# A change to a kernel

A Trainium2 kernel in raw Bass. Each change is traced through the code before it is run; then its result is given, and at the end why.

## The inputs

From the reference program:

~~~python
D_MODEL = 1024
BATCH = 1
SEQ = 1024
DEPTH = 1
DEC_BATCH = 1
DEC_SEQ = 32
PAST_LEN = 512
CHUNK = 64
D_PLE = 256
D_MIX = D_MODEL
D_A = D_MIX // 4
H_A = 4
GMLP_CHUNK = 128
D_B = D_MIX // 4
CONV_W = 3
D_C = D_MIX // 2
H_C = 4
DV_C = D_C // H_C
DK_C = DV_C // 2
GATE_RANK = 16
GATE_TAU = 16.0
D_FF = 2816
EPS = 1e-6
SPLIT_SIZES = (D_A, D_A, D_B, D_B, D_B, H_C * DK_C, H_C * DK_C, D_C, D_C, GATE_RANK)
P_TOT = sum(SPLIT_SIZES)
SPLIT_IDX = tuple(int(s) for s in np.cumsum(SPLIT_SIZES)[:-1])
kernel_name = "hybrid_streaming_gmlp_conv_gla_step"
_drawn_inputs = setup_inputs
def setup_inputs(seed: int = 0) -> dict:
    key = jax.random.key(seed)
    ks = jax.random.split(key, 32)
    def nrm(k, shape, scale=1.0):
        return jax.random.normal(k, shape, jnp.float32) * scale
    def gain(k, shape):
        return 1.0 + 0.05 * jax.random.normal(k, shape, jnp.float32)
    return {
        "x_prompt": nrm(ks[0], (BATCH, SEQ, D_MODEL)),
        "x_sample": nrm(ks[1], (DEC_BATCH, DEC_SEQ, D_MODEL)),
        "p_prompt": nrm(ks[2], (DEPTH, BATCH, SEQ, D_PLE)),
        "p_sample": nrm(ks[3], (DEPTH, DEC_BATCH, DEC_SEQ, D_PLE)),
        "state_conv": nrm(ks[4], (DEPTH, DEC_BATCH, CONV_W - 1, D_B)),
        "state_gla": nrm(ks[5], (DEPTH, DEC_BATCH, H_C, DK_C, DV_C), 0.5),
        "norm_ffn1": gain(ks[6], (DEPTH, D_MODEL)),
        "w_ffn1_gate": nrm(ks[7], (DEPTH, D_MODEL, D_FF), D_MODEL ** -0.5),
        "w_ffn1_up": nrm(ks[8], (DEPTH, D_MODEL, D_FF), D_MODEL ** -0.5),
        "w_ffn1_down": nrm(ks[9], (DEPTH, D_FF, D_MODEL), D_FF ** -0.5),
        "norm_mix": gain(ks[10], (DEPTH, D_MODEL)),
        "w_in": nrm(ks[11], (DEPTH, D_MODEL, P_TOT), D_MODEL ** -0.5),
        "w_s": nrm(ks[12], (DEPTH, H_A, GMLP_CHUNK, GMLP_CHUNK), GMLP_CHUNK ** -0.5),
        "b_s": 1.0 + 0.01 * jax.random.normal(ks[13], (DEPTH, H_A, GMLP_CHUNK), jnp.float32),
        "conv_w": nrm(ks[14], (DEPTH, CONV_W, D_B), CONV_W ** -0.5),
        "w_gate2": nrm(ks[15], (DEPTH, GATE_RANK, H_C * DK_C), GATE_RANK ** -0.5),
        "b_gate2": nrm(ks[16], (DEPTH, H_C * DK_C), 0.1),
        "gla_norm": gain(ks[17], (DEPTH, D_C)),
        "w_o": nrm(ks[18], (DEPTH, D_MIX, D_MODEL), D_MIX ** -0.5),
        "norm_ffn2": gain(ks[19], (DEPTH, D_MODEL)),
        "w_ffn2_gate": nrm(ks[20], (DEPTH, D_MODEL, D_FF), D_MODEL ** -0.5),
        "w_ffn2_up": nrm(ks[21], (DEPTH, D_MODEL, D_FF), D_MODEL ** -0.5),
        "w_ffn2_down": nrm(ks[22], (DEPTH, D_FF, D_MODEL), D_FF ** -0.5),
        "norm_ple": gain(ks[23], (DEPTH, D_MODEL)),
        "w_ple_gate": nrm(ks[24], (DEPTH, D_MODEL, D_MODEL), D_MODEL ** -0.5),
        "w_ple_proj": nrm(ks[25], (DEPTH, D_PLE, D_MODEL), D_PLE ** -0.5),
        "final_norm": gain(ks[26], (D_MODEL,)),
    }
def setup_inputs(seed=0):
    import zlib
    import numpy as np
    out = dict(_drawn_inputs(seed))
    spreads = {}
    factors = {'b_s': 8.0, 'gla_norm': 3.966, 'norm_ffn2': 3.879, 'norm_ple': 8.0}
    for name, (base, spread) in spreads.items():
        noise = np.random.default_rng([zlib.crc32(name.encode()), seed]).standard_normal(out[name].shape)
        drawn = base * np.exp(spread * noise) if base else spread * noise
        out[name] = __import__('jax').numpy.asarray(drawn.astype(out[name].dtype))
    for name, factor in factors.items():
        out[name] = (out[name] * factor).astype(out[name].dtype)
    return out
~~~

## The kernel

This version passes the check below. Parts that the changes do not touch are left out, as marked.

~~~python
from contextlib import ExitStack
import concourse.bass as bass
from concourse import mybir
P = 128
F32 = mybir.dt.float32
F32R = mybir.dt.float32r
ALU = mybir.AluOpType
ACT = mybir.ActivationFunctionType
def hybrid_trunk(nc, a, o):
    (y_prompt, y_sample, conv_prompt, gla_prompt, conv_sample, gla_sample, v_sample) = o
    depth, batch, seq, d_ple = a["p_prompt"].shape
    _, dec_batch, dec, d = a["x_sample"].shape[0:1] + a["x_sample"].shape[0:1] + a["x_sample"].shape[1:]
    assert depth == 1 and batch == 1 and dec_batch == 1
    ff = a["w_ffn1_gate"].shape[2]
    T = seq + dec
    KT = d // P
    FT = ff // P
    NB = 3
    TB = T // NB
# ... lines 20 to 34 left out
    PAIRS = FT // 2
    KP = KT // 2
    HT, TQ = T // 2, T // 4
# ... lines 38 to 43 left out
    UP_UNITS = 2 * PAIRS
    DOWN_UNITS = NQ * len(CHUNKS)
    UNITS = UP_UNITS + DOWN_UNITS
    assert UNITS % 2 == 0 and UP_UNITS % 2 == 0 and CHUNKS[-1][1] - CHUNKS[-1][0] < KP
    SET_A, SET_B = 0, 1
    uses = [0, 0]
    released = [[], []]
# ... lines 51 to 67 left out
    g_r = g_big[NTILE:] + [take((SET_B, SET_A)[i % 2]) for i in range(3)]
    u_r = u_big[NTILE:] + [take_unit(g) for g in g_r[1:]]
    g_wo = [take((SET_A, SET_B)[j % 2]) for j in range(KT)]
    u_wo = [take_unit(g) for g in g_wo]
    g_gate = [take(SET_A) for _ in range(KT)]
    g_proj = [take(SET_B, counted=False) for _ in range(KT)]
    FIN_TILES = [range(0, TB // P), range(TB // P, 2 * TB // P), range(2 * TB // P, NTILE + 1)]
# ... lines 75 to 81 left out
    N_MIX_IN = GL_ROWS // rank + heads + 2
    def used_up(n):
        return done[n - 2]
    FIRST_PRODUCTS = 8
    FIRST_RING = (0, 1, 2, 6)
# ... lines 87 to 97 stand in the diff
    DRAINS = 4 * UP_UNITS + NPROD * DOWN_UNITS
    def drained(u, n, i=0):
        f, local = u // UNITS, u % UNITS
        if local < UP_UNITS:
            return DRAINS * f + 4 * local + n - 2 + 8 * i
        return DRAINS * f + 4 * UP_UNITS + NPROD * (local - UP_UNITS) + n - 2
    def gated(k, n, i=0):
        return 3 * k + n + 1 + 3 * i
    X_OP_AT = ({}, {})
    order = [(idx, m) for idx in (0, 1, 7, 5, 2) for m in range(KP)] + [(4, None)]
    order += [(3, m) for m in range(KP)] + [(6, None)]
    for n, (idx, only) in enumerate(order):
        for m in range(KP) if only is None else (only,):
# ... lines 111 to 122 stand in the diff
        if m < KP - 1:
            return KP + (KP - 1) * late + m + 1
        return KP + 2 * (KP - 1) + late + 1
    ctx = ExitStack()
    with ctx:
# ... lines 128 to 153 left out
        SPARE = RING + NPROD * 2 * KP * P * 4
# ... lines 155 to 165 left out
        sr = at("sr", [P, 4, HT], F32, SPARE + P)
# ... lines 167 to 239 left out
        ps = ctx.enter_context(nc.psum_tensor("ps", [P, 8, 512], F32))
# ... lines 241 to 252 left out
        act_rd = sem("act_rd")
        dve_rd = sem("dve_rd")
        xop_hi = sem("xop_hi")
        xop_lo = sem("xop_lo")
# ... lines 257 to 260 left out
        t4_raw = sem("t4_raw")
# ... lines 262 to 270 left out
        log_set = sem("log_set")
# ... lines 272 to 277 left out
        free = [sem("free_a"), sem("free_b")]
# ... lines 279 to 293 left out
        sq_added = sem("sq_added")
# ... lines 295 to 297 left out
        r_set = sem("r_set")
# ... lines 299 to 396 left out
        def x_op_hi(f, idx):
            return op_hi[SLOT_OF[f][idx]]
        def x_op_lo(f, idx):
            return op_lo[SLOT_OF[f][idx]]
        def x_op_raw(f, idx):
            return op_raw[SLOT_OF[f][idx]]
        def chunk_of(u):
            return CHUNKS[(u % UNITS - UP_UNITS) // NQ]
        def pairs_of(u):
            if u % UNITS < UP_UNITS:
                return KP
            return chunk_of(u)[1] - chunk_of(u)[0]
        def last_of_chunk(u):
            n = u % UNITS
            return n == UP_UNITS - 1 or (n > UP_UNITS and (n - UP_UNITS) % NQ == NQ - 1 and n < UNITS - 1)
        def first_of_chunk(u):
            return u % UNITS >= UP_UNITS and (u % UNITS - UP_UNITS) % NQ == 0
        def up_before(u):
            return u // UNITS * UP_UNITS + u % UNITS
        def chunks_before(u):
            return u // UNITS * len(CHUNKS) + (u % UNITS - UP_UNITS) // NQ
        def over_token_tiles(eng, body):
            body(0, 0)
            body(0, 1)
            with eng.Fori(1, NTILE // 2) as p:
                body(p, 0)
# ... lines 423 to 431 stand in the diff
            return {1: r_sample, 2: r_sample_ffn, 3: ps[:, 3, TB:TB + dec]}[norm]
        def x_tokens(t):
            if t == NTILE:
                return xin_s[0:dec, :]
            return xin_a[:, t, :] if t < X_LOW else xin_b[:, t - X_LOW, :]
# ... lines 437 to 501 left out
        def _(sp):
            def load(n, src, dst=None):
                b = n % 2
                if n == 0:
                    sp.wait_ge(wop_lo, nth(NPROD, UNITS - 1, 0))
                elif n >= 2:
                    sp.wait_ge(w_lo, n - 1)
                if n == u_ple[0]:
                    sp.wait_ge(wop_lo, nth(NPROD, 2 * UNITS - 1, 0))
# ... lines 511 to 513 left out
            def load_up(u, w, cs, i=0):
                if not (isinstance(i, int) and u + 2 * i < 2):
                    sp.wait_ge(wop_lo, nth(NPROD, u - 1, 0, i))
                sp.dma_start(wpair[u % 2][:], column_tile(w, cs)).then_inc(wp_landed[u % 2], 16)
            def load_down(u, wd):
                sp.wait_ge(wop_lo, nth(NPROD, u - 1, 0))
# ... lines 520 to 667 left out
        def _(pool):
            def add_square(norm, j):
                pool.wait_ge(sq_set, KT * (norm - 1) + j + 1)
                if j > 1:
                    pool.wait_ge(sq_added, (KT - 1) * (norm - 1) + j - 1)
                pool.tensor_tensor(sum_of[norm][:], sum_of[norm][:], sq_of(norm, j)[:], ALU.add
                                   ).then_inc(sq_added, 1)
            def w_sums(u, i=0):
                npair = pairs_of(u)
                m = slice(0, npair)
                first = u % UNITS == 0
# ... lines 679 to 755 left out
            for c in range(2):
                pool.memset(zp[:, c, 0:2], 0.0)
                first = row_of["state_conv"] + c
# ... lines 759 to 792 left out
        def _(act):
            def split_hi(n, width=P):
# ... lines 795 to 797 left out
                if n == 0:
                    act.wait_ge(wop_lo, nth(NPROD, UNITS, 0))
                if n == u_ple[0]:
                    act.wait_ge(wop_lo, nth(NPROD, 2 * UNITS, 0))
                if width == rank:
                    act.activation(rank_parts(b, 0), rank_columns(b), ACT.Copy).then_inc(w_hi, 1)
                else:
                    act.activation(wh[b][:], staged(n)[:], ACT.Copy).then_inc(w_hi, 1)
# ... lines 806 to 815 left out
            def x_hi(norm, j):
                act.activation(xh_of(norm, j), x[:, j, :], ACT.Copy, scale=gain(norm, j)).then_inc(xg_hi, 1)
# ... lines 818 to 825 left out
            def first_norm_roots():
                act.wait_ge(x_sq, NTILE + 1)
                act.activation(rcol[:, 0:NTILE], ss[:, 0:NTILE], ACT.Sqrt, bias=eps[:], scale=1.0 / d)
                act.activation(rcol[0:dec, NTILE:NTILE + 1], ss[0:dec, NTILE:NTILE + 1], ACT.Sqrt,
                               bias=eps[0:dec], scale=1.0 / d).then_inc(rms_set, 1)
            def first_norm_copies():
                act.wait_ge(r_full, 1)
                act.activation(r[:, 0:seq].rearrange("p (b n) -> p b n", b=2), ps[:, 0:2, :], ACT.Copy)
                act.activation(r[:, seq:T], r_sample_of(0), ACT.Copy
                               ).then_inc(r_set, 1)
            def norm_log(norm):
                act.wait_ge(r_full, norm + 1)
                act.activation(r[:, seq:T], r_sample_of(norm), ACT.Ln, bias=eps[:])
                act.activation(r[:, 0:seq].rearrange("p (b n) -> p b n", b=2),
                               ps[:, r_banks(norm):r_banks(norm) + 2, :], ACT.Ln, bias=eps[:]).then_inc(log_set, 1)
            def norm_scale(norm):
                act.wait_ge(log_set, norm)
                act.activation(r[:], r[:], ACT.Exp, scale=-0.5).then_inc(r_set, 1)
            def w_op_hi(u, idx, i=0):
                npair = pairs_of(u)
                if idx in (0, 1, 6):
                    n, k = {0: (1, 1), 1: (1, 2), 6: (2, 2)}[idx]
                    wait_w_pair(act, u, n, i)
                    src = w_block(u, n, k, npair)
                else:
                    act.wait_ge(s_sum, nth(4, u, {3: 1, 2: 2, 4: 3, 5: 4}[idx], i))
                    src = wr_raw[idx][:, 0:npair]
                if u % UNITS > 0:
                    act.wait_ge(prod, made(u - 1, idx, i))
                act.activation(wr_hi[idx][:, 0:npair], src, ACT.Copy).then_inc(wop_hi, 1)
            def x_part_hi(f, idx, m):
                k, t = {0: (1, 1), 1: (2, 1), 5: (2, 2), 7: (1, 2)}[idx]
                act.activation(x_op_hi(f, idx)[:, m, :], x_block(k, t, m), ACT.Copy,
                               scale=gain(2 * f, 2 * m + k - 1)).then_inc(xop_hi, 1)
            def y12(f, m, idx):
                act.activation(x_op_raw(f, idx)[:, m, :], x_block(1, 2, m), ACT.Copy,
                               scale=gain(2 * f, 2 * m)).then_inc(y12_set, 1)
            def t1_hi(f, m, n):
                act.wait_ge(t1_raw, n)
                act.activation(x_op_hi(f, 3)[:, m, :], x_op_raw(f, 3)[:, m, :], ACT.Copy,
                               scale=gain(2 * f, 2 * m)).then_inc(xop_hi, 1)
            def t2_hi(f, m):
                act.wait_ge(t2_raw, KP * f + m + 1)
                act.activation(x_op_hi(f, 2)[:, m, :], x_op_raw(f, 2)[:, m, :], ACT.Copy
                               ).then_inc(xop_hi, 1)
            def t3_late_hi(m):
                act.wait_ge(t3_raw, t3_at(1, m, True))
                act.activation(x_op_hi(1, 4)[:, m, :], x_op_raw(1, 4)[:, m, :], ACT.Copy).then_inc(xop_hi, 1)
            def p_hi_round(g):
# ... lines 875 to 883 stand in the diff
            def silu(q):
                act.activation(sr[:, q, :], sr[:, q, :], ACT.Silu).then_inc(silu_set, 1)
            def h_part_hi(u, n):
                c = chunks_before(u)
                p0, p1 = chunk_of(u)
                f = u // UNITS
                act.wait_ge(hop_in[n], 16 * (c + 1))
                act.activation(x_op_hi(f, n)[:, 0:p1 - p0], x_op_raw(f, n)[:, KP - (p1 - p0):KP], ACT.Copy
                               ).then_inc(hop_hi, 1)
            def gate(f, it, i=0):
                u, k = UNITS * f + 2 * it, PAIRS * f + it
                act.wait_ge(h_set, 3 * (k - 1) + 1 + 3 * i)
                first_sum(u, 0, sr[:, 0, :], i)
# ... lines 897 to 899 left out
                first_sum(u, 2, sr[:, 1, :], i)
                act.wait_ge(g_set, gated(k, 1, i))
                silu(0)
                first_sum(u, 3, sr[:, 2, :], i)
# ... lines 904 to 912 left out
            def up(f, it, i=0, last=False):
# ... lines 914 to 920 left out
                act.wait_ge(dve_rd, drained(u - 1, 4, i))
# ... lines 922 to 939 left out
            def down(f, w):
# ... lines 941 to 943 left out
                for idx in (0, 1, 3, 2, 4, 5, 6):
# ... lines 945 to 954 left out
                    if 0 < before < NQ - 1 and idx in (1, 3):
                        act.wait_ge(dve_rd, drained(u, 0))
                        square(norm, 2 * (before - 1) + idx // 3)
                    if before == NQ - 1:
                        if idx == 0:
                            act.wait_ge(dve_rd, drained(u, 0))
# ... lines 961 to 971 left out
                        elif idx == 4:
                            split_hi(u_va[0] if f == 0 else u_ple[1])
                        elif idx == 5:
                            act.wait_ge(dve_rd, drained(u, 6))
                            x_hi(norm, KT - 2)
                            square(norm, KT - 2)
                        elif idx == 6:
                            act.wait_ge(dve_rd, drained(u, 7))
                            x_hi(norm, KT - 1)
                            square(norm, KT - 1)
            def ffn_rest(f):
# ... lines 983 to 985 left out
                    gate(f, 1, i)
                    up(f, 1, i)
                gate(f, PAIRS - 1)
                up(f, PAIRS - 1, last=True)
                for w in range(DOWN_UNITS):
# ... lines 991 to 997 stand in the diff
                    norm_scale(2)
                w_op_hi(u + 1, 3)
                w_op_hi(u + 1, 2)
                w_op_hi(u + 1, 4)
                act.wait_ge(g_set, gated(PAIRS * f, 1))
# ... lines 1003 to 1009 left out
            def first_hi(n):
                act.wait_ge(w0_landed[n // 2], 16)
                act.activation(wr_hi[FIRST_RING[n]][:], w_block(0, *FIRST_LEFT[n]), ACT.Copy).then_inc(wop_hi, 1)
            def first_copy(q, at_product, n, t):
                act.wait_ge(prod, at_product)
                act.activation(two(sr[:, q, :]), first_result(n, t), ACT.Copy).then_inc(act_rd, 1)
# ... lines 1016 to 1054 left out
            first_sum(1, 0, hq[:, 0, :])
            act.wait_ge(t3_raw, KP)
            act.activation(x_op_hi(0, 4)[:], x_op_raw(0, 4)[:], ACT.Copy).then_inc(xop_hi, 1)
            first_norm_roots()
            t1_hi(0, 0, 1)
            t1_hi(0, 1, 1)
            first_sum(1, 2, hq[:, 3, :])
            t1_hi(0, 2, 1)
            t1_hi(0, 3, 1)
# ... lines 1064 to 1070 stand in the diff
            for n, q in enumerate((0, 2, 1, 3)):
                act.wait_ge(g_set, n + 1)
                silu(q)
            w_op_hi(2, 3)
            w_op_hi(2, 2)
            w_op_hi(2, 4)
# ... lines 1077 to 1083 left out
            act.activation(w2_parts, w2[0:GL_ROWS, :], ACT.Copy).then_inc(w2_set, 1)
            act.wait_ge(free[g_gl[0]], released[g_gl[0]][g_gl[1]])
            act.activation(gl_parts, gl, ACT.Copy).then_inc(gl_set, 1)
# ... lines 1087 to 1110 left out
            def mixers(p, e, w=P):
                t = 2 * p + e
                first = isinstance(t, int) and t == 0
                if first:
                    act.wait_ge(zeroed, 3)
                    act.wait_ge(free[SET_B], released[SET_B][g_qkv[0][1]])
                    act.wait_ge(free[SET_A], released[SET_A][g_qkv[1][1]])
# ... lines 1118 to 1125 left out
                act.wait_ge(full[SET_A], g_big[0][1] + t)
                act.activation(wh[n % 2][:], wst[n % 2][:], ACT.Copy).then_inc(w_hi, 1)
# ... lines 1128 to 1130 left out
                act.activation(v_n[0:w, :], ps[0:w, 3, :], ACT.Copy).then_inc(v_n_set, 1)
# ... lines 1132 to 1168 left out
            def gate_silu(h):
                s, use = g_r[h]
                act.wait_ge(free[s], released[s][use])
                act.activation(r_gate[:], r_gate[:], ACT.Silu).then_inc(r_silu, 1)
            def y_part(k):
# ... lines 1174 to 1185 left out
                act.activation(xh[:, k, :], y_of(k), ACT.Copy).then_inc(y_hi, 1)
# ... lines 1187 to 1215 left out
            for j in range(KT):
# ... lines 1217 to 1236 left out
                act.wait_ge(free[s], released[s][use])
                if j == KT - 2:
                    x_part_hi(1, 0, KP - 1)
# ... lines 1240 to 1243 left out
                if m == 0:
                    act.wait_ge(y_lo, KT)
                if m < KP - 1:
                    x_part_hi(1, 0, m)
                x_part_hi(1, 1, m)
# ... lines 1249 to 1265 stand in the diff
                if j == 0:
                    p_hi_round(0)
                    p_hi_round(1)
                    act.wait_ge(p_in, 48)
                    act.activation(wph[:, :, 0:P], wpst[:, :, 0:P], ACT.Copy).then_inc(wp_hi, 1)
# ... lines 1271 to 1273 left out
                elif j < KT - 1:
                    split_hi(u_ple[j + 1])
                if j == 0:
                    act.activation(wph[:, :, P:d], wpst[:, :, P:d], ACT.Copy).then_inc(wp_hi, 1)
                if j < KT - 1:
                    act.wait_ge(free[SET_A], released[SET_A][g_gate[j][1]])
# ... lines 1280 to 1282 left out
            def last_sigmoid(blk):
                cs = slice(blk * TB, blk * TB + TB)
# ... lines 1285 to 1313 left out
        def _(dve):
            def split_lo(n, width=P):
                b = n % 2
                dve.wait_ge(w_hi, n + 1)
                if width == rank:
                    dve.tensor_tensor(rank_parts(b, 1), rank_columns(b), rank_parts(b, 0).bitcast(F32),
                                      ALU.subtract).then_inc(w_lo, 1)
# ... lines 1321 to 1337 left out
            def add_square(norm, j):
                dve.wait_ge(sq_set, KT * (norm - 1) + j + 1)
                if j > 1:
                    dve.wait_ge(sq_added, (KT - 1) * (norm - 1) + j - 1)
                dve.tensor_tensor(sum_of[norm][:], sum_of[norm][:], sq_of(norm, j)[:], ALU.add
                                  ).then_inc(sq_added, 1)
            def w_op_lo(u, idx, i=0):
                npair = pairs_of(u)
                m = slice(0, npair)
                dve.wait_ge(wop_hi, nth(NPROD, u, HI_AT[idx], i))
                if idx in (0, 1, 6):
                    n, k = {0: (1, 1), 1: (1, 2), 6: (2, 2)}[idx]
                    src = w_block(u, n, k, npair)
                else:
                    if idx in (2, 3):
                        dve.wait_ge(s_sum, nth(4, u, 4 if idx == 2 else 2, i))
                    src = wr_raw[idx][:, m]
                dve.tensor_tensor(wr_lo[idx][:, m], src, wr_hi[idx][:, m].bitcast(F32), ALU.subtract
                                  ).then_inc(wop_lo, 1)
            def w_sum(u, n, i=0):
# ... lines 1358 to 1364 left out
                elif n == 2:
                    dve.wait_ge(s_sum, nth(4, u, 1, i))
                    dve.tensor_tensor(wr_raw[2][:, m], wr_raw[3][:, m], w_block(u, 1, 1, npair), ALU.subtract
                                      ).then_inc(s_sum, 1)
                elif n == 3:
                    dve.wait_ge(prod, made(u - 1, 4, i))
                    dve.tensor_tensor(wr_raw[4][:, m], w_block(u, 1, 1, npair), w_block(u, 2, 1, npair),
                                      ALU.subtract).then_inc(s_sum, 1)
                else:
                    dve.wait_ge(prod, made(u - 1, 5, i))
                    dve.wait_ge(s_sum, nth(4, u, 2, i))
                    dve.tensor_tensor(wr_raw[5][:, m], w_block(u, 1, 2, npair), wr_raw[2][:, m], ALU.subtract
                                      ).then_inc(s_sum, 1)
            def x_part_lo(f, idx, m):
                k, t = {0: (1, 1), 1: (2, 1), 5: (2, 2), 7: (1, 2)}[idx]
                dve.wait_ge(xop_hi, X_OP_AT[f][idx, m])
                dve.scalar_tensor_tensor(x_op_lo(f, idx)[:, m, :], x_block(k, t, m),
                                         gain(2 * f, 2 * m + k - 1), x_op_hi(f, idx)[:, m, :].bitcast(F32),
                                         ALU.mult, ALU.subtract).then_inc(xop_lo, 1)
            def t1_sum(f, m0, m1):
                dve.tensor_tensor(x_op_raw(f, 3)[:, m0:m1, :], x_block(1, 2)[:, m0:m1], x_block(1, 1)[:, m0:m1],
                                  ALU.subtract).then_inc(t1_raw, 1)
            def t3_sum(f, m):
                dve.wait_ge(y12_set, t3_at(f, m))
                dve.scalar_tensor_tensor(x_op_raw(f, 4 if f == 0 else 2)[:, m, :], x_block(2, 2, m),
                                         gain(2 * f, 2 * m + 1), x_op_raw(f, 2)[:, m, :],
                                         ALU.mult, ALU.subtract).then_inc(t3_raw, 1)
            def t3_late_sum(m):
                dve.wait_ge(y12_set, t3_at(1, m, True))
                dve.scalar_tensor_tensor(x_op_raw(1, 4)[:, m, :], x_block(2, 2, m), gain(2, 2 * m + 1),
                                         x_op_raw(1, 4)[:, m, :], ALU.mult, ALU.subtract).then_inc(t3_raw, 1)
            def t2_sum(f, m):
                dve.wait_ge(t3_raw, t3_at(f, m))
                dve.scalar_tensor_tensor(x_op_raw(f, 2)[:, m, :], x_block(1, 1, m), gain(2 * f, 2 * m),
                                         x_op_raw(f, 4 if f == 0 else 2)[:, m, :], ALU.mult, ALU.add
                                         ).then_inc(t2_raw, 1)
            def t2_lo(f, m):
                dve.wait_ge(xop_hi, X_OP_AT[f][2, m])
                dve.tensor_tensor(x_op_lo(f, 2)[:, m, :], x_op_raw(f, 2)[:, m, :],
                                  x_op_hi(f, 2)[:, m, :].bitcast(F32), ALU.subtract).then_inc(xop_lo, 1)
            def t1_lo(f, m):
                dve.wait_ge(xop_hi, X_OP_AT[f][3, m])
                dve.scalar_tensor_tensor(x_op_lo(f, 3)[:, m, :], x_op_raw(f, 3)[:, m, :], gain(2 * f, 2 * m),
                                         x_op_hi(f, 3)[:, m, :].bitcast(F32), ALU.mult, ALU.subtract
                                         ).then_inc(xop_lo, 1)
            def t3_late_lo(m):
                dve.wait_ge(xop_hi, X_OP_AT[1][4, m])
                dve.tensor_tensor(x_op_lo(1, 4)[:, m, :], x_op_raw(1, 4)[:, m, :],
                                  x_op_hi(1, 4)[:, m, :].bitcast(F32), ALU.subtract).then_inc(xop_lo, 1)
            def t4_pieces(f, m0, m1):
                if f == 0:
                    dve.wait_ge(prod, FIRST_PRODUCTS - 1)
                for m in range(m0, m1):
                    dve.wait_ge(xop_hi, X_OP_AT[f][2, m])
# ... lines 1419 to 1438 stand in the diff
                dve.tensor_tensor(sr[:, q, :], sr[:, q, :], r_of(q), ALU.mult).then_inc(g_set, 1)
            def gate_last(u, i=0):
                dve.wait_ge(prod, made(u, 6, i))
                dve.tensor_tensor(two(sr[:, 3, :]), product_of(u, 6), two(r_of(3)), ALU.mult
                                  ).then_inc(dve_rd, 1)
            def silu_scaled(k, n, q, i=0):
                dve.wait_ge(silu_set, 4 * k + n + 4 * i)
                dve.tensor_tensor(sr[:, q, :], sr[:, q, :], r_of(q), ALU.mult).then_inc(sr_set, 1)
            def h_product(u, k, n, slot, q, i=0):
                dve.wait_ge(dve_rd, drained(u, n, i))
                dve.wait_ge(sr_set, 4 * k + n + 4 * i)
                dve.tensor_tensor(hq[:, slot, :], hq[:, slot, :], sr[:, q, :], ALU.mult).then_inc(h_set, 1)
            def h_part_lo(u, n):
# ... lines 1452 to 1456 left out
                dve.tensor_tensor(x_op_lo(f, n)[:, low], x_op_raw(f, n)[:, low],
                                  x_op_hi(f, n)[:, 0:p1 - p0].bitcast(F32), ALU.subtract).then_inc(hop_lo, 1)
# ... lines 1459 to 1507 left out
            def h_sums(k, i=0):
                dve.wait_ge(h_set, 3 * k + 3 + 3 * i)
                dve.tensor_tensor(hq[:, 4, :], hq[:, 5, :], hq[:, 3, :], ALU.subtract).then_inc(t_set, 1)
                dve.wait_ge(t_set, 4 * k + 1 + 4 * i)
                dve.tensor_tensor(hq[:, 2, :], hq[:, 4, :], hq[:, 0, :], ALU.add).then_inc(t_set, 1)
                dve.tensor_tensor(hq[:, 3, :], hq[:, 3, :], hq[:, 0, :], ALU.subtract).then_inc(t_set, 1)
            def h_last(u, k, i=0):
                dve.wait_ge(prod, made(u, 6, i))
                dve.wait_ge(sr_set, 4 * k + 4 + 4 * i)
                dve.tensor_tensor(two(hq[:, 1, :]), product_of(u, 6), two(sr[:, 3, :]), ALU.mult
                                  ).then_inc(dve_rd, 1)
            def h_last_sum(u, k, i=0):
                dve.wait_ge(dve_rd, drained(u, 4, i))
                dve.wait_ge(t_set, 4 * k + 2 + 4 * i)
                dve.tensor_tensor(hq[:, 6, :], hq[:, 1, :], hq[:, 2, :], ALU.subtract).then_inc(t_set, 1)
# ... lines 1523 to 1547 left out
            def add_product(u, idx):
# ... lines 1549 to 1554 left out
                dve.scalar_tensor_tensor(acc_, product_of(u, idx), 0.5, acc_, ALU.mult, ALU.add
                                         ).then_inc(dve_rd, 1)
# ... lines 1557 to 1599 left out
            def down(f, w):
# ... lines 1601 to 1610 left out
                for idx in range(NPROD):
# ... lines 1612 to 1626 left out
                    if last:
# ... lines 1628 to 1630 left out
                        elif idx == 2:
                            x_lo(norm, 0)
                            x_lo(norm, 1)
                        elif idx == 3:
                            split_lo(*((u_gl, rank) if f == 0 else (u_ple[0],)))
                        elif idx in (4, 5):
                            x_lo(norm, idx - 2)
                if last:
# ... lines 1639 to 1642 left out
                    add_square(norm, KT - 2)
                    add_square(norm, KT - 1)
                elif w == DOWN_UNITS - 3:
                    add_square(norm, 1)
                elif w == DOWN_UNITS - 2:
                    add_square(norm, 2)
                    add_square(norm, 3)
# ... lines 1650 to 1660 stand in the diff
                gate_scaled(u, 2, 2)
                gate_scaled(u, 3, 1)
                w_op_lo(u + 1, 2)
                w_op_lo(u + 1, 5)
                gate_last(u)
# ... lines 1666 to 1678 left out
            def first_lo(n):
                dve.wait_ge(wop_hi, n + 1)
                ring = FIRST_RING[n]
                dve.tensor_tensor(wr_lo[ring][:], w_block(0, *FIRST_LEFT[n]), wr_hi[ring][:].bitcast(F32),
                                  ALU.subtract).then_inc(wop_lo, 1)
            def first_copy(q, at_product, n, t):
                dve.wait_ge(prod, at_product)
                dve.tensor_copy(two(sr[:, q, :]), first_result(n, t)).then_inc(dve_rd, 1)
            def first_scaled(q):
                dve.tensor_tensor(sr[:, q, :], sr[:, q, :], r_of(q), ALU.mult).then_inc(g_set, 1)
# ... lines 1689 to 1734 left out
            dve.wait_ge(xop_hi, X_OP_AT[0][4, 0])
            dve.tensor_tensor(x_op_lo(0, 4)[:], x_op_raw(0, 4)[:], x_op_hi(0, 4)[:].bitcast(F32), ALU.subtract
                              ).then_inc(xop_lo, 1)
            first_norm_inverse()
            t4_pieces(0, KP // 2, KP)
# ... lines 1740 to 1746 stand in the diff
            dve.wait_ge(act_rd, 2)
# ... lines 1748 to 1754 stand in the diff
            w_sum(2, 1)
            w_sum(2, 2)
            w_op_lo(2, 3)
            silu_scaled(0, 1, 0)
            h_product(1, 0, 1, 0, 0)
            w_sum(2, 3)
            w_op_lo(2, 4)
            second_sum(1, 1, 5, hq[:, 3, :])
# ... lines 1763 to 1779 left out
            def keep(use, slot):
                src = result(use)
                dve.tensor_tensor(blocks(mix[:, slot, :]), src, blocks(r[:]), ALU.mult
                                  ).then_inc(free[use[0]], 1)
            split_lo(u_va[1])
            dve.wait_ge(r_set, 2)
            s, use = g_gl
            dve.wait_ge(full[s], use + 1)
            dve.tensor_tensor(blocks(gl), banks(s)[0:GL_ROWS], blocks(r[0:GL_ROWS]), ALU.mult
                              ).then_inc(free[s], 1)
# ... lines 1790 to 1798 left out
            def z_min(c):
                s, use = g_z[c]
                dve.wait_ge(z_abs, c + 1)
                dve.tensor_scalar(blocks(mix[:, K_ + c, :]), banks(s),
                                  cols[:, row_of["b_gate2"] + c:row_of["b_gate2"] + c + 1], 0.0,
                                  ALU.add, ALU.min).then_inc(free[s], 1)
# ... lines 1805 to 1812 left out
            for c in range(NPAIR):
                s, use = g_z[c]
                dve.wait_ge(z_log, c + 1)
                dve.wait_ge(free[s], released[s][use])
# ... lines 1817 to 1822 left out
            for c in range(NPAIR):
                dve.wait_ge(e_r, 2 * c + 1)
                src = result(g_qkv[c])
                dve.scalar_tensor_tensor(blocks(mix[:, Q_ + c, :]), src, float(dk) ** -0.5,
                                         blocks(mix[:, Q_ + c, :]), ALU.mult, ALU.mult
                                         ).then_inc(free[g_qkv[c][0]], 1)
                split_lo(u_qkv[3 + c])
            for c in range(NPAIR):
# ... lines 1831 to 1833 left out
                dve.tensor_tensor(blocks(mix[:, K_ + c, :]), src, blocks(mix[:, K_ + c, :]), ALU.mult
                                  ).then_inc(free[s], 1)
                dve.wait_ge(free[s], released[s][use])
# ... lines 1837 to 1849 left out
            def mixers(p, e, w=P):
                t = 2 * p + e
                first = isinstance(t, int) and t == 0
# ... lines 1853 to 1921 left out
            def scale_r(h):
# ... lines 1923 to 1927 left out
                dve.tensor_tensor(blocks(r_gate[:]), src, blocks(r[:]), ALU.mult
                                  ).then_inc(free[g_r[h][0]], 1)
# ... lines 1930 to 1977 left out
            for j in range(KT):
# ... lines 1979 to 1997 left out
                src = result(g_wo[j])
                dve.tensor_tensor(blocks(x[:, j, :]), src, blocks(x[:, j, :]), ALU.add
                                  ).then_inc(free[g_wo[j][0]], 1)
                if j == KT - 2:
                    dve.wait_ge(free[g_wo[j][0]], released[g_wo[j][0]][g_wo[j][1]])
                    x_part_lo(1, 0, KP - 1)
# ... lines 2004 to 2006 left out
                dve.wait_ge(free[g_wo[j][0]], released[g_wo[j][0]][g_wo[j][1]])
                dve.wait_ge(free[g_wo[j - 1][0]], released[g_wo[j - 1][0]][g_wo[j - 1][1]])
                if m < KP - 1:
                    x_part_lo(1, 0, m)
                else:
                    for k in range(KP // 2, KP):
                        t1_lo(1, k)
                x_part_lo(1, 1, m)
# ... lines 2015 to 2031 stand in the diff
                w = min(4 * P, T - 4 * P * g)
                cs = slice(4 * P * g, 4 * P * g + w)
                dve.wait_ge(p_hi, g + 1)
                dve.tensor_tensor(hp_lo[:, :, cs], p_ps(g)[:, :, 0:w], hp_hi[:, :, cs].bitcast(F32), ALU.subtract
                                  ).then_inc(p_lo, 1)
            def wp_part_lo(n, cs):
                dve.wait_ge(wp_hi, n + 1)
                dve.tensor_tensor(wpl[:, :, cs], wpst[:, :, cs], wph[:, :, cs].bitcast(F32), ALU.subtract
                                  ).then_inc(wp_lo, 1)
            for j in range(KT):
                if j == 0:
# ... lines 2043 to 2047 left out
                    dve.wait_ge(r_set, 4)
                elif j < KT - 1:
# ... lines 2050 to 2055 left out
                dve.tensor_tensor(blocks(tg[:]), src, blocks(r[:]), ALU.mult).then_inc(free[SET_A], 1)
# ... lines 2057 to 2106 left out
        def _(pe):
            def wait_free(s, use):
                if use > 0:
                    pe.wait_ge(free[s], released[s][use - 1])
                else:
                    pe.wait_ge(dve_rd, drained(UNITS - 1, 6))
# ... lines 2113 to 2119 left out
            def project(n, s, ready=None, hooks={}, norm=1, tell_used=False):
                pe.wait_ge(w_lo, n + 1)
                b = n % 2
                for k in range(KT):
                    if ready is not None:
                        pe.wait_ge(ready[0], ready[1] + k + 1)
# ... lines 2126 to 2142 left out
            def norm_means(norm):
                pe.wait_ge(sq_added, (KT - 1) * norm)
                pe.matmul(r_sample_of(norm), ones[:], sum_of[norm][:, seq:T], start=True, stop=True)
                means(sum_of[norm], r_banks(norm)).then_inc(r_full, 1)
# ... lines 2147 to 2152 left out
            def product(u, idx, i=0, ready=False, beside={}):
                f = u // UNITS
                npair = pairs_of(u)
                out = bank_of(u, idx)
                xh_, xl_ = x_op_hi(f, idx), x_op_lo(f, idx)
                pe.wait_ge(wop_lo, nth(NPROD, u, LO_AT[idx], i))
                for m in range(npair):
                    if ready:
                        pe.wait_ge(xop_lo, X_OP_AT[f][idx, m])
                    for w_, x_, n in ((wr_hi, xh_, m), (wr_hi, xl_, KP - npair + m), (wr_lo, xh_, m)):
                        for h in range(2):
                            last = pe.matmul(ps[:, out + h, 0:TQ], w_[idx][:, m, :],
                                             x_[:, n, h * TQ:h * TQ + TQ],
                                             start=idx in (0, 1, 3) and m == 0 and w_ is wr_hi and x_ is xh_,
                                             stop=m == npair - 1 and w_ is wr_lo,
                                             skip_group_check=idx not in (0, 1, 3))
                    if m == npair - 1:
                        last.then_inc(prod, 1)
                    if m in beside:
# ... lines 2172 to 2206 stand in the diff
                out = (0, 0, 4, 4, 0, 0, 2, 2)[n]
                ring, xh_, xl_ = FIRST_RING[left], x_op_hi(0, right), x_op_lo(0, right)
                pe.wait_ge(wop_lo, left + 1)
                for m in range(KP):
                    pe.wait_ge(xop_lo, X_OP_AT[0][right, m])
# ... lines 2212 to 2221 left out
            def first_unit():
# ... lines 2223 to 2227 left out
                pe.wait_ge(act_rd, 1)
# ... lines 2229 to 2233 left out
            def second_unit():
                product(1, 0)
                pe.wait_ge(act_rd, 2)
                product(1, 1)
                pe.wait_ge(act_rd, nth(3, 1, 1))
                product(1, 2, ready=True)
                pe.wait_ge(dve_rd, 2)
                first_norm_spread()
                pe.wait_ge(act_rd, nth(3, 1, 2))
                product(1, 4, ready=True)
                pe.wait_ge(r_set, 1)
                product(1, 3, ready=True)
                pe.wait_ge(act_rd, nth(3, 1, 3))
                product(1, 5)
                pe.wait_ge(dve_rd, drained(1, 2))
                product(1, 6, ready=True)
            def down_unit(f, w):
                u = UNITS * f + UP_UNITS + w
                for idx in range(NPROD):
                    if idx == 0:
                        pe.wait_ge(dve_rd, drained(u - 2, 4 if w < 2 else 7))
                    elif idx == 1:
                        pe.wait_ge(dve_rd, drained(u - 1, 1 if w == 0 else 2))
                    elif idx == 3:
                        pe.wait_ge(dve_rd, drained(u - 1, 3 if w == 0 else 6))
                    else:
                        pe.wait_ge(dve_rd, drained(u, {2: 1, 4: 3, 5: 4, 6: 5}[idx]))
                    if first_of_chunk(u):
                        pe.wait_ge(hop_lo, NPROD * chunks_before(u) + idx + 1)
                    product(u, idx)
            def ffn(f):
                u = UNITS * f
                if f == 0:
# ... lines 2267 to 2274 stand in the diff
                up_unit(u + UP_UNITS - 2)
                up_unit(u + UP_UNITS - 1)
                for w in range(DOWN_UNITS):
                    down_unit(f, w)
            def x_tile(t):
# ... lines 2280 to 2285 left out
                w = P if t < NTILE else dec
# ... lines 2287 to 2332 left out
            pe.wait_ge(r_set, 2)
# ... lines 2334 to 2340 left out
            def mixers(p, e, w=P):
                t = 2 * p + e
                first = isinstance(t, int) and t == 0
# ... lines 2344 to 2353 left out
                def attention():
                    pe.wait_ge(st_q_set, t + 1)
                    if first:
                        pe.wait_ge(free[SET_B], released[SET_B][g_qkv[6][1]])
# ... lines 2358 to 2520 left out
def kernel(**inputs):
# ... lines 2522 to 2532 left out
    _, batch, dec, _ = inputs["p_sample"].shape
# ... lines 2534 to 2542 left out
~~~

## The check

Each version is built for the chip and then run in the instruction-level simulator with its race detector on. The run must end, and the outputs must be finite and agree with the reference within bounds. A version can fail by a data race, a semaphore race, a deadlock, NaN or inf, wrong values, a read of memory that it has not written, or a refusal by the build. The simulator fills memory that was never written with NaN and refuses most reads of bytes that still belong to an earlier tile.

## Change 1, to the kernel above

~~~diff
--- before.py
+++ after.py
@@ -87,11 +87,16 @@
     FIRST_LEFT = ((1, 1), (1, 2), (2, 1), (2, 2))
     FIRST_LAST = {0: 5, 1: 6, 2: 7, 3: 4, 4: 4, 5: 4, 6: 8}
     LESS = {NPROD: NPROD - 4, 3: 1, 4: 4}
+    ENTRY_AT = (0, 1, 3, 2, 5, 4, 7)
     def made(u, idx, i=0):
         if u == 0:
             return FIRST_LAST[idx]
         if u == 1 and isinstance(i, int):
             idx = {3: 4, 4: 3}.get(idx, idx)
+        if u == UNITS and isinstance(i, int):
+            idx = ENTRY_AT[idx]
+        if u == UNITS + 1 and idx == 0 and isinstance(i, int):
+            idx = -1
         return NPROD * (u - 1) + FIRST_PRODUCTS + idx + 1 + 2 * NPROD * i
     def nth(per_unit, u, n, i=0):
         return per_unit * u + n - LESS[per_unit] + 2 * per_unit * i
@@ -111,12 +116,10 @@
             X_OP_AT[0][idx, m] = n + 1
     X_OPS_1 = len(order)
     order = [(idx, m) for m in range(KP - 1) for idx in (0, 1, 2)]
-    order += [(0, KP - 1)] + [(3, m) for m in range(KP)] + [(1, KP - 1), (2, KP - 1)]
-    order += [(4, m) for m in range(KP)] + [(5, m) for m in range(KP)]
+    order += [(0, KP - 1)] + [(3, m) for m in range(KP)] + [(1, KP - 1), (5, 0), (5, 1), (2, KP - 1)]
+    order += [(5, m) for m in range(2, KP)] + [(4, m) for m in range(KP)] + [(6, m) for m in range(KP)]
     for n, key in enumerate(order):
         X_OP_AT[1][key] = X_OPS_1 + n + 1
-    for m in range(KP):
-        X_OP_AT[1][6, m] = X_OPS_1 + len(order) + 1
     def t3_at(f, m, late=False):
         if f == 0:
             return m + 1
@@ -423,9 +426,9 @@
                 body(p, 1)
             body(NTILE // 2, 0, dec)
         r_sample = ps[:, SETS[SET_A], TB:TB + dec]
-        r_sample_ffn = ps[:, 4, TB:TB + dec]
+        r_sample_ffn = ps[:, 2, TB:TB + dec]
         def r_banks(norm):
-            return 0 if norm == 0 else 6
+            return {0: 0, 1: 6, 2: 4, 3: 6}[norm]
         def r_sample_of(norm):
             if norm == 0:
                 return ps[:, 2, TB:TB + dec]
@@ -875,9 +878,12 @@
                 w = min(4 * P, T - 4 * P * g)
                 act.wait_ge(p_full, g + 1)
                 act.activation(hp_hi[:, :, 4 * P * g:4 * P * g + w], p_ps(g)[:, :, 0:w], ACT.Copy).then_inc(p_hi, 1)
-            def t4_hi(f):
-                act.wait_ge(t4_raw, (KP + 1) * (f + 1))
-                act.activation(x_op_hi(f, 6)[:], x_op_raw(f, 6)[:], ACT.Copy).then_inc(xop_hi, 1)
+            def t4_hi_whole():
+                act.wait_ge(t4_raw, KP + 1)
+                act.activation(x_op_hi(0, 6)[:], x_op_raw(0, 6)[:], ACT.Copy).then_inc(xop_hi, 1)
+            def t4_hi(m):
+                act.wait_ge(t4_raw, 2 * KP + 1 + m + 1)
+                act.activation(x_op_hi(1, 6)[:, m, :], x_op_raw(1, 6)[:, m, :], ACT.Copy).then_inc(xop_hi, 1)
             def first_sum(u, idx, dst, i=0):
                 act.wait_ge(prod, made(u, idx, i))
                 act.activation(two(dst), product_of(u, idx), ACT.Copy).then_inc(act_rd, 1)
@@ -991,7 +997,8 @@
                     down(f, w)
             def first_gate_end(f):
                 u = UNITS * f
-                w_op_hi(u + 1, 0)
+                if f == 0:
+                    w_op_hi(u + 1, 0)
                 w_op_hi(u + 1, 1)
                 if f > 0:
                     norm_log(2)
@@ -1064,7 +1071,7 @@
             first_norm_copies()
             w_op_hi(1, 5)
             w_op_hi(1, 6)
-            t4_hi(0)
+            t4_hi_whole()
             first_sum(1, 3, hq[:, 5, :])
             w_op_hi(2, 0)
             w_op_hi(2, 1)
@@ -1249,17 +1256,22 @@
                 if m < KP - 1:
                     y12(1, m, 2)
                 square(2, j)
+                if m == KP - 1:
+                    first_sum(UNITS, 0, sr[:, 0, :])
+                    x_part_hi(1, 5, 0)
+                    x_part_hi(1, 5, 1)
                 t2_hi(1, m)
-            first_sum(UNITS, 0, sr[:, 0, :])
+            x_part_hi(1, 5, 2)
+            x_part_hi(1, 5, 3)
+            first_sum(UNITS, 3, sr[:, 2, :])
             for m in range(KP):
                 t3_late_hi(m)
-            for m in range(KP):
-                x_part_hi(1, 5, m)
             first_sum(UNITS, 2, sr[:, 1, :])
-            first_sum(UNITS, 3, sr[:, 2, :])
             act.wait_ge(sq_added, (KT - 1) * 2)
             w_op_hi(UNITS, 6)
-            t4_hi(1)
+            w_op_hi(UNITS + 1, 0)
+            for m in range(KP):
+                t4_hi(m)
             first_gate_end(1)
             ffn_rest(1)
             for j in range(KT):
@@ -1419,20 +1431,30 @@
                     dve.scalar_tensor_tensor(x_op_raw(f, 6)[:, m, :], x_block(2, 1, m), gain(2 * f, 2 * m + 1),
                                              x_op_hi(f, 2)[:, m, :].bitcast(F32), ALU.mult, ALU.subtract
                                              ).then_inc(t4_raw, 1)
-            def t4_sum(f):
-                dve.wait_ge(t4_raw, (KP + 1) * f + KP)
-                dve.wait_ge(xop_lo, X_OP_AT[f][2, KP - 1])
-                dve.tensor_tensor(x_op_raw(f, 6)[:], x_op_raw(f, 6)[:], x_op_lo(f, 2)[:].bitcast(F32),
+            def t4_sum_whole():
+                dve.wait_ge(t4_raw, KP)
+                dve.wait_ge(xop_lo, X_OP_AT[0][2, KP - 1])
+                dve.tensor_tensor(x_op_raw(0, 6)[:], x_op_raw(0, 6)[:], x_op_lo(0, 2)[:].bitcast(F32),
                                   ALU.subtract).then_inc(t4_raw, 1)
-            def t4_lo(f):
-                dve.wait_ge(xop_hi, X_OP_AT[f][6, 0])
-                dve.tensor_tensor(x_op_lo(f, 6)[:], x_op_raw(f, 6)[:], x_op_hi(f, 6)[:].bitcast(F32),
+            def t4_lo_whole():
+                dve.wait_ge(xop_hi, X_OP_AT[0][6, 0])
+                dve.tensor_tensor(x_op_lo(0, 6)[:], x_op_raw(0, 6)[:], x_op_hi(0, 6)[:].bitcast(F32),
                                   ALU.subtract).then_inc(xop_lo, 1)
+            def t4_sum(m):
+                dve.wait_ge(t4_raw, KP + 1 + m + 1)
+                dve.wait_ge(xop_lo, X_OP_AT[1][2, m])
+                dve.tensor_tensor(x_op_raw(1, 6)[:, m, :], x_op_raw(1, 6)[:, m, :],
+                                  x_op_lo(1, 2)[:, m, :].bitcast(F32), ALU.subtract).then_inc(t4_raw, 1)
+            def t4_lo(m):
+                dve.wait_ge(xop_hi, X_OP_AT[1][6, m])
+                dve.tensor_tensor(x_op_lo(1, 6)[:, m, :], x_op_raw(1, 6)[:, m, :],
+                                  x_op_hi(1, 6)[:, m, :].bitcast(F32), ALU.subtract).then_inc(xop_lo, 1)
             def r_of(q):
                 return r[:, 0:HT] if q in (0, 3) else r[:, HT:T]
             def second_sum(u, v, idx, first, i=0):
                 dve.wait_ge(prod, made(u, idx, i))
-                dve.wait_ge(act_rd, nth(3, v, {1: 1, 5: 2, 4: 3}[idx], i))
+                copied = {1: 1, 4: 2, 5: 3} if u == UNITS else {1: 1, 5: 2, 4: 3}
+                dve.wait_ge(act_rd, nth(3, v, copied[idx], i))
                 dve.tensor_tensor(two(first), product_of(u, idx), two(first), ALU.add).then_inc(dve_rd, 1)
             def gate_scaled(u, n, q, i=0):
                 dve.wait_ge(dve_rd, drained(u, n, i))
@@ -1650,11 +1672,15 @@
             def first_gate_end(f):
                 u, v, k = UNITS * f, UP_UNITS * f, PAIRS * f
                 second_sum(u, v, 4, sr[:, 2, :])
-                t4_lo(f)
-                w_op_lo(u + 1, 0)
+                t4_sum(0)
+                t4_sum(1)
+                for m in range(KP):
+                    t4_lo(m)
+                    if m < KP - 2:
+                        t4_sum(m + 2)
                 w_op_lo(u + 1, 1)
+                second_sum(u, v, 5, sr[:, 1, :])
                 w_op_lo(u + 1, 3)
-                second_sum(u, v, 5, sr[:, 1, :])
                 w_op_lo(u + 1, 4)
                 dve.wait_ge(r_set, 2 * f + 1)
                 gate_scaled(u, 1, 0)
@@ -1740,7 +1766,7 @@
             for m in range(KP):
                 t1_lo(0, m)
             second_sum(1, 1, 1, hq[:, 0, :])
-            t4_sum(0)
+            t4_sum_whole()
             w_op_lo(1, 5)
             w_op_lo(1, 6)
             dve.wait_ge(r_set, 1)
@@ -1748,7 +1774,7 @@
             dve.wait_ge(dve_rd, 2)
             for q in (0, 2, 1, 3):
                 first_scaled(q)
-            t4_lo(0)
+            t4_lo_whole()
             second_sum(1, 1, 4, hq[:, 5, :])
             w_op_lo(2, 0)
             w_op_lo(2, 1)
@@ -2015,17 +2041,21 @@
                 t3_sum(1, m)
                 t2_sum(1, m)
                 if m == KP - 1:
-                    t3_late_sum(m)
+                    x_part_lo(1, 5, 0)
+                    x_part_lo(1, 5, 1)
                 t2_lo(1, m)
-                add_square(2, j)
+                if m < KP - 1:
+                    add_square(2, j)
+            x_part_lo(1, 5, 2)
+            x_part_lo(1, 5, 3)
+            t3_late_sum(KP - 1)
             for m in range(KP):
                 t3_late_lo(m)
-            for m in range(KP):
-                x_part_lo(1, 5, m)
             second_sum(UNITS, UP_UNITS, 1, sr[:, 0, :])
+            add_square(2, KT - 1)
+            w_op_lo(UNITS, 6)
+            w_op_lo(UNITS + 1, 0)
             t4_pieces(1, 0, KP)
-            t4_sum(1)
-            w_op_lo(UNITS, 6)
             first_gate_end(1)
             ffn_rest(1)
             def p_lo_round(g):
@@ -2172,35 +2202,43 @@
                         beside[m]()
             def up_unit(u, i=0):
                 v = up_before(u)
-                f = u // UNITS
-                local = u % UNITS
-                first = local == 0
-                if local > 1:
-                    pe.wait_ge(dve_rd, drained(u - 2, 4, i))
-                elif not first:
-                    pe.wait_ge(r_set, 2 * f + 1)
-                else:
-                    pe.wait_ge(free[SET_A], released[SET_A][g_wo[-2][1]])
-                product(u, 0, i, first)
-                if not first:
-                    pe.wait_ge(dve_rd, drained(u - 1, 1, i))
-                else:
-                    pe.wait_ge(free[SET_B], released[SET_B][g_wo[-1][1]])
-                product(u, 1, i, first)
+                pe.wait_ge(dve_rd, drained(u - 2, 4, i))
+                product(u, 0, i)
+                pe.wait_ge(dve_rd, drained(u - 1, 1, i))
+                product(u, 1, i)
+                up_unit_end(u, v, i)
+            def up_unit_end(u, v, i=0):
                 pe.wait_ge(act_rd, nth(3, v, 1, i))
-                product(u, 2, i, first)
-                if not first:
-                    pe.wait_ge(dve_rd, drained(u - 1, 3, i))
-                product(u, 3, i, first)
+                product(u, 2, i)
+                pe.wait_ge(dve_rd, drained(u - 1, 3, i))
+                product(u, 3, i)
                 pe.wait_ge(act_rd, nth(3, v, 2, i))
-                product(u, 4, i, first)
-                if first:
-                    pe.wait_ge(dve_rd, drained(u, 1))
-                    norm_means(2)
+                product(u, 4, i)
                 pe.wait_ge(act_rd, nth(3, v, 3, i))
-                product(u, 5, i, first)
+                product(u, 5, i)
                 pe.wait_ge(dve_rd, drained(u, 2, i))
-                product(u, 6, i, first)
+                product(u, 6, i)
+            def entry_units():
+                u, v = UNITS, UP_UNITS
+                pe.wait_ge(free[SET_A], released[SET_A][g_wo[-2][1]])
+                product(u, 0, ready=True)
+                pe.wait_ge(free[SET_B], released[SET_B][g_wo[-1][1]])
+                product(u, 1, ready=True)
+                product(u, 3, ready=True)
+                pe.wait_ge(act_rd, nth(3, v, 1))
+                product(u, 2, ready=True)
+                pe.wait_ge(act_rd, nth(3, v, 2))
+                product(u, 5, ready=True)
+                pe.wait_ge(act_rd, nth(3, v, 3))
+                product(u, 4, ready=True)
+                product(u + 1, 0)
+                pe.wait_ge(dve_rd, drained(u, 1))
+                norm_means(2)
+                pe.wait_ge(dve_rd, drained(u, 2))
+                product(u, 6, ready=True)
+                pe.wait_ge(log_set, 2)
+                product(u + 1, 1)
+                up_unit_end(u + 1, v + 1)
             def first_product(n, beside={}):
                 left = (0, 1, 2, 3)[n % 4]
                 right = (0, 1, 0, 1, 7, 5, 7, 5)[n]
@@ -2267,8 +2305,7 @@
                     first_unit()
                     second_unit()
                 else:
-                    up_unit(u)
-                    up_unit(u + 1)
+                    entry_units()
                 with pe.Fori(0, PAIRS - 2) as i:
                     up_unit(u + 2, i)
                     up_unit(u + 3, i)
~~~

### Trace

1. The diff in order.
   - `made`: `ENTRY_AT` remaps unit UNITS, and (UNITS+1, 0) gets -1 (`prod`).
   - `X_OP_AT[1]`: idx 5 moves ahead of idx 4, and idx 6 gets KP entries (`xop_hi`, `xop_lo`).
   - `r_sample_ffn`: bank 4 to bank 2. `r_banks(2)`: 6 to 4.
   - ACT: t4 hi is split into whole and per-m forms. `w_op_hi(u+1,0)` is hoisted. `first_sum` order becomes 0, 3, 2, with idx 5 parts interleaved.
   - DVE: per-m `t4_sum`/`t4_lo`, a `copied` map in `second_sum`, `add_square(2,KT-1)` later, and second_sum 5 before `w_op_lo(u+1,3)`.
   - PE: `up_unit` loses its first-unit branches. `entry_units` issues 0, 1, 3, 2, 5, 4, (u+1,0), norm_means(2), 6, (u+1,1), then the rest.

2. `prod`. With NPROD=7 and B=7(UNITS-1)+8, products 0,1,3,2,5,4 of UNITS bring it to B+1..B+6, (u+1,0) to B+7, product 6 to B+8. `made` gives idx 3→B+3, 2→B+4, 5→B+5, 4→B+6, 6→B+8. For (UNITS+1,0) it gives 7·UNITS+8+0 = B+7. For (UNITS+1,1) it gives 7·UNITS+8+2 = B+9, which is right. No loop wait with a register i is on (UNITS+1,0). Counts agree.

3. `xop` order. ACT at m=3 issues (1,3), (5,0), (5,1), (2,3), then (5,2), (5,3), (4,0..3), (6,0..3). The list has the same order. DVE issues x_part_lo(1,1,3), (5,0), (5,1), t2_lo(3), (5,2), (5,3), the t3_late_lo calls, then the t4_lo calls. Equal.

4. `t4_raw`. The first FFN leaves 5. `t4_pieces(1)` makes 6..9, and t4_sum(m) waits 6+m. The sums make 10..13, and t4_hi(m) waits 9+m+1 = 10+m. The last, m=3, waits 13, the final value. The interleave sum0, sum1, lo0, sum2, lo1, sum3, lo2, lo3 never asks for a later sum. Closed.

5. `act_rd` and accumulation. Product 5 adds onto product 3's banks and needs the copy of 3; that copy is now second, and PE waits `nth(3, v, 2)`. Product 4 adds onto the 0/2 group and needs the copy of 2, third; PE waits `nth(3, v, 3)`. `copied = {1: 1, 4: 2, 5: 3}` matches: sr2 comes from copy 3 and sr1 from copy 2. `dve_rd` keeps the order 1, 4, 5, gate_last, so `drained` stays right.

6. Does the new order deadlock? ACT's `first_sum(UNITS,0)` before t2_hi(1,3) needs product 0, whose last operand (0,KP-1) was made at j = KT-2. DVE's second_sum 1 needs product 1 and copy 1, both ahead. ACT then waits sq_added 14. DVE adds the last square after second_sum 1, and the square was issued before that copy. `w_op_hi(UNITS+1,0)` waits product (UNITS,0). PE's (u+1,0) waits `w_op_lo(UNITS+1,0)`, which precedes t4_pieces. `log_set` 2 needs r_full 3 from norm_means(2), which comes before that wait. No cycle.

7. Which banks do the products use? `bank_of` is left out, but the passing code fixes most of it. `second_unit` starts product(1,0) with no wait, while unit 0 used banks 0, 4 and 2, so the odd group is at 6. It holds product(1,3) until `r_set` 1, after norm 0's sample copy is read from bank 2. In the old entry, norm_means(2) wrote banks 6, 7 and 4 after product 4 with product 5 still to accumulate onto product 3. A start in product 3's bank would have cleared its bits, so bank 4 cannot be product 3's. That gives even group 0/1, product 3 and 5 in 2/3, product 1 in 4/5, odd group 6/7.

8. Is norm_means(2) safe in banks 4/5? Product 1's reader is second_sum 1, and PE waits `drained(u, 1)`. Next writer product(u+1,1) waits `log_set` 2, after ACT has read those banks. This is ordered.

9. Is the sample mean safe in bank 2? PE writes `ps[:, 2, 352:384]` with start=True. Product 5 has been issued, so clearing the bits costs no sum, and columns 0:264 keep their data. The bank still has a reader to come: `second_sum(u, v, 5, sr[:, 1, :])` has DVE read banks 2 and 3. The waits before the PE write are `drained(u, 1)`, `act_rd` 3 and sq_added 14, plus the operands of (u+1,0). The read of product 5 is `drained(u, 3)`, which PE does not wait for here.

10. Could another chain order them? DVE before that read waits for prod B+6 (product 4), t4_hi and `wop_hi` of (u+1,1). ACT issues `w_op_hi(u+1, 1)` before `norm_log(2)`, so none of these follow norm_means(2). In the other direction PE needs only second_sum 1, add_square and `w_op_lo(UNITS+1, 0)`, all earlier on DVE. PE runs product (u+1,0) and then the mean. DVE runs second_sum 4, four t4_sum, four t4_lo, one w_op_lo and then the read. Neither side orders the two.

11. Does this matter with disjoint columns? The Trainium skill page on PSUM says a TensorE write and a VectorE read of the same bank and quadrant at once raise PSUM_COLLISION, even at disjoint columns. The output spans all partitions, so all quadrants are shared. `norm_log(2)` on ACT also reads bank 2 after r_full only, again unordered against the DVE read. The old placement had neither: bank 4's only reader was covered by `drained(u, 1)`, and banks 6/7 were idle.

12. Remaining places. Product (u+1,3) writes bank 2 after `drained(u,3)` and `log_set` 2, fine. The `w_sums` waits on 4 and 5 take remapped counts and each guards its own buffer. `SLOT_OF` and the home of `sq_of` are left out, so aliasing of the earlier idx 5 parts and sr writes cannot be checked. Each `made` or `drained` call is consistent.

13. Weighing. The counts, arithmetic and liveness hold. The one fault is bank 2: PE's sample mean and ACT's log read against DVE's read of product 5. It is an absence of order, and would be met as a PSUM bank conflict rather than as wrong numbers. Residual doubt concerns how strictly disjoint columns in one bank are judged and the hidden `bank_of`. The forecast is a data race.

Verdict before the run: it fails with a data race (chance of passing: 27 in 100).

### Result

The version failed with a data race.

~~~text
PsumBankConflict: PSUM bank conflict (core 0): DVE READ(ps) and the earlier PE WRITE(ps) both use PSUM bank 2, partitions 0-31, and nothing orders them: the earlier instruction is PE instruction #8321 and engine DVE is only synchronized with PE instructions through #8296.
Prior Instruction I-11160 :  PE Matmult wait:S[sq_added]>=14 out=[dt.float32@ps_set+1376:[[4096, 128], [1, 32]]] in=[dt.float32@r_57_set+1024:[[1056, 128], [1, 32]], dt.float32@ones_50_set:[[128, 128], [1, 128]]] start_tensor_calc=True stop_tensor_calc=True tile_size=(128, 128) tile_position=(0, 0) 
Current Instruction I-4176 : DVE TensorTensor wait:S[act_rd]>=68 out=[dt.float32@sr_103_set+528:[[2112, 128], [1, 528]]] in=[dt.float32@ps_set+1024:[[4096, 128], [512, 2], [1, 264]], dt.float32@sr_103_set+528:[[2112, 128], [1, 528]]] op=AluOpType.add  update:S[dve_rd]++1
~~~

## Trying a fix

Steps 9 to 11 found it: the prior PE Matmult, waiting for `sq_added` >= 14, is the sample mean in bank 2; DVE's current TensorTensor is `second_sum(u, v, 5, ...)`. `norm_means(2)` must wait for `drained(u, 3)`; this keeps the new product order and bank plan.

~~~diff
--- before.py
+++ after.py
@@ -2233,5 +2233,5 @@
                 product(u, 4, ready=True)
                 product(u + 1, 0)
-                pe.wait_ge(dve_rd, drained(u, 1))
+                pe.wait_ge(dve_rd, drained(u, 3))
                 norm_means(2)
                 pe.wait_ge(dve_rd, drained(u, 2))
~~~

`drained(u, 3)` covers second sums 1, 4 and 5, so PE and then ACT's log touch bank 2 after DVE's read. DVE reaches that sum without `r_full` or `r_set` 3, and ACT issues `w_op_hi(u + 1, 1)` before `norm_log(2)`, so no cycle forms. No count changes. The remaining risk is a later fault hidden behind the first, likely in left-out bank or slot maps. Chance of passing: 85 in 100.

The patched version passed the check.

The run confirms that the new wait orders bank 2 for this check; the patched version was not run on a chip. It cures the fault by adding the missing order. It gives up an overlap: the mean can no longer run beside DVE's t4 sums, which precede second sum 5. The wait for `drained(u, 2)` after it is now redundant. The order of the products stays as the change set it.

## Why change 1 failed

The rule is in the Trainium skill's PSUM page: two engines on one bank and quadrant at once collide even at disjoint columns, raising `PSUM_COLLISION` and mostly giving wrong reads. A chip would be harmed whenever the accesses overlap. Before the change the sample went to bank 4, whose product 1 reader `drained(u, 1)` covered; that bank layout is likely only, as `bank_of` is left out.

The trace in hindsight. The forecast was right, for the right cause; steps 9 and 10 decided it. Step 7, "starts product(1,0) with no wait", is false: `product` itself waits on `wop_lo`; what is absent there is a printed wait for the bank. Step 10, "PE needs only second_sum 1, add_square and `w_op_lo(UNITS+1, 0)`", is false: the ready product 4 also waits on `xop_lo` from `t3_late_lo`, and products wait on other `w_op_lo` calls; all are earlier on DVE, so the finding stands. Step 9's list of the waits before the PE write leaves the same ones out. Step 7's bank map rested on inference without `bank_of`; the first result confirms banks 2 and 3 for product 5, which DVE's operand `[512, 2]` from `ps` + 1024 names, and that disjoint columns still conflict, but not the rest of the map. Step 11's ACT read of bank 2 is a likely second conflict; the patched version orders it too, through `drained(u, 3)` and `r_full`. Step 13's "rather than as wrong numbers" holds for the check's report only: on a chip a colliding read mostly returns wrong data.

To carry over. When a change moves a PSUM result to another bank or reorders the accesses around it, list every access that another engine may still have pending in that bank and those quadrants, at any columns, and check that a wait, direct or through a chain, orders each of them against the new write and its reads.
